# A change to a kernel

A Trainium2 kernel in Tile. Each change is traced through the code before it is run; then its result is given, and at the end why.

## The inputs

From the reference program:

~~~python
D_MODEL = 1024
BATCH = 1
SEQ = 512
DEPTH = 1
N_MEM = 256
HEAD_DIM = 64
NSA_HEADS = 8
NSA_KV_HEADS = 2
NSA_GROUP = NSA_HEADS // NSA_KV_HEADS
NSA_WIDTH = NSA_HEADS * HEAD_DIM
KV_WIDTH = NSA_KV_HEADS * HEAD_DIM
RWKV_HEADS = 8
RWKV_WIDTH = RWKV_HEADS * HEAD_DIM
MIX_WIDTH = NSA_WIDTH + RWKV_WIDTH
CMP_LEN = 32
CMP_STRIDE = 16
CMP_HIDDEN = 256
SEL_BLOCK = 64
SEL_TOP = 16
WINDOW = 512
Q_BLOCK = 128
DECAY_LORA = 64
AAA_LORA = 64
GATE_LORA = 128
N_BUCKETS = 32
MAX_DISTANCE = 2048
XATTN_HEADS = 4
XATTN_HEAD = D_MODEL // XATTN_HEADS
D_FF = -(-(8 * D_MODEL) // (3 * 256)) * 256
RMS_EPS = 1e-6
LNX_EPS = 64e-5
FORCE_SCORE = 1e4
NEG_SCORE = -1e9
NSA_SIZES = (NSA_WIDTH,) + (KV_WIDTH,) * 6 + (NSA_HEADS * 3,)
RWKV_SIZES = (RWKV_WIDTH,) * 3 + (DECAY_LORA, AAA_LORA, GATE_LORA)
NSA_COLS = sum(NSA_SIZES)
RWKV_COLS = sum(RWKV_SIZES)
IN_COLS = NSA_COLS + RWKV_COLS
kernel_name = 'hybrid_nsa_rwkv7_block'
~~~

The reference program's inputs, by name, type and shape:

~~~text
x: float32 [1, 512, 1024]
mem: float32 [1, 256, 1024]
rel_bias: float32 [32, 8]
norm_f_g: float32 [1024]
norm_mix_g: float32 [1, 1024]
w_in: float32 [1, 1024, 3096]
nsa_gate_b: float32 [1, 24]
cmp_pe_k: float32 [1, 32, 64]
cmp_pe_v: float32 [1, 32, 64]
cmp_k_w1: float32 [1, 2048, 256]
cmp_k_b1: float32 [1, 256]
cmp_k_w2: float32 [1, 256, 64]
cmp_v_w1: float32 [1, 2048, 256]
cmp_v_b1: float32 [1, 256]
cmp_v_w2: float32 [1, 256, 64]
rwkv_mu: float32 [1, 1792]
rwkv_w0: float32 [1, 512]
rwkv_w_up: float32 [1, 64, 512]
rwkv_a0: float32 [1, 512]
rwkv_a_up: float32 [1, 64, 512]
rwkv_g_up: float32 [1, 128, 512]
rwkv_k_k: float32 [1, 512]
rwkv_k_a: float32 [1, 512]
rwkv_r_k: float32 [1, 8, 64]
rwkv_lnx_w: float32 [1, 512]
rwkv_lnx_b: float32 [1, 512]
w_out: float32 [1, 1024, 1024]
norm_x_g: float32 [1, 1024]
norm_mem_g: float32 [1, 1024]
w_q_x: float32 [1, 1024, 1024]
w_kv_x: float32 [1, 1024, 2048]
w_o_x: float32 [1, 1024, 1024]
norm_ffn_g: float32 [1, 1024]
w_gate: float32 [1, 1024, 2816]
w_up: float32 [1, 1024, 2816]
w_down: float32 [1, 2816, 1024]
~~~

## The kernel

This version passes the check below. Parts that the changes do not touch are left out, as marked.

~~~python
import math
from contextlib import ExitStack
import numpy as np
import concourse.bass as bass
import concourse.tile as tile
from concourse import mybir
F32 = mybir.dt.float32
F32R = mybir.dt.float32r
AF = mybir.ActivationFunctionType
ALU = mybir.AluOpType
D = 1024
T = 512
NM = 256
DFF = 2816
NF = DFF // 128
KD = D // 128
RW0 = 1304
CW = -0.5 * math.exp(-0.5)
NQ, NT, NU = 26, 10, 4
C_ID, C_TRI, C_BONE, C_CEN, C_MASK, C_VAL = 0, 128, 256, 384, 512, 640
def _constants():
    p = np.arange(128)
    same = (p[:, None] // 64) == (p[None, :] // 64)
    ident = np.eye(128)
    tri = same & (p[:, None] <= p[None, :])
    bone = same * 1.0
    cen = ident - bone / 64.0
    s = p[:, None] % 64
    c = p[None, :]
    mask = np.where(c < 64, s < c, s <= c - 64)
    val = (p[:, None] >= 31) * 1.0
    cst = np.concatenate([ident, tri, bone, cen, mask, val], axis=1).astype(np.float32)
    dist = np.arange(640) - 127
    n = np.maximum(dist, 0)
    nf = np.maximum(n, 1).astype(np.float32)
    large = 16 + (np.log(nf / np.float32(16)) / math.log(2048 / 16) * 16).astype(np.int32)
    bucket = np.where(n < 16, n, np.minimum(large, 31))
    oneh = np.zeros((33, 640), np.float32)
    live = dist >= 0
    oneh[bucket[live], np.arange(640)[live]] = 1.0
    oneh[32, ~live] = 1.0
    return cst, oneh
INV_LAG, CH_LAG = 28.0, 1.4
ADJ, MUL = {}, {}
class Threads:
    def __init__(self, mark, **pools):
        self.clock, self.q, self.ev, self.n, self.mark = 0.0, [], {}, 0, mark
        self.pools = pools
    def add(self, prio, name, gen, at=0.0):
        self.q.append([prio, self.n, max(at, self.clock), None, gen, name, 0])
        self.n += 1
    def done(self, ev, lag=0.0):
        self.ev[ev] = self.clock + lag
    def fits(self, t):
        return t[3] is None or (isinstance(t[3], dict) and all(self.pools[p] >= n for p, n in t[3].items()))
    def free(self, **kw):
        for p, n in kw.items():
            self.pools[p] += n
    def run(self):
        while self.q:
            for t in self.q:
                if isinstance(t[3], str) and t[3] in self.ev:
                    t[2], t[3] = max(t[2], self.ev[t[3]]) + ADJ.get(t[5].split()[0] + ":%d" % t[6], 0.0), None
            live = [t for t in self.q if self.fits(t)]
            assert live, (self.pools, [(t[5], t[6], t[3]) for t in self.q])
            ready = [t for t in live if t[2] <= self.clock]
            if not ready:
                self.clock = min(t[2] for t in live)
                continue
            t = min(ready, key=lambda t: (t[0], t[1]))
            if t[3]:
                for p, n in t[3].items():
                    self.pools[p] -= n
                t[3] = None
            self.mark(t[5] + ":%d" % t[6])
            t[6] += 1
            try:
                y = next(t[4])
            except StopIteration:
                self.q.remove(t)
                continue
            if isinstance(y, (str, dict)):
                t[3] = y
            else:
                t[2] = self.clock + y * MUL.get(t[5].split()[0], 1.0) + ADJ.get(t[5].split()[0] + ":%d" % t[6], 0.0)
def _body(ctx, tc, I, out, dbg=None, upto=99, mark=lambda s: None):
    nc = tc.nc
    V, A, G, PE = nc.vector, nc.scalar, nc.gpsimd, nc.tensor
    ps1 = bass.MemoryType.PSUM
    cp = ctx.enter_context(tc.tile_pool(name="cp", bufs=1))
    pp = ctx.enter_context(tc.tile_pool(name="pp", bufs=1))
    qp = ctx.enter_context(tc.tile_pool(name="qp", bufs=1, space=ps1))
    dp = ctx.enter_context(tc.tile_pool(name="dp", bufs=1, space=bass.MemoryType.DRAM))
    cnt = [0]
    def nm(s):
        cnt[0] += 1
        return f"{s}_{cnt[0]}"
    def mk(tag, bufs):
        def f(shape=(128, 512), dt=F32, n=tag):
            return pp.tile(list(shape), dt, tag=tag, bufs=bufs, name=nm(n))
        return f
    def mkp(tag, bufs, w=512):
        def f(shape=None, n=tag):
            return qp.tile(list(shape or (128, w)), F32, tag=tag, bufs=bufs, name=nm(n))
        return f
    tX = mk("XN", 2)
    tQ = mk("Q", NQ)
    tT = mk("T", NT)
    tU = mk("U", NU)
    tI = mk("WI", 1)
    tW = mk("W", 2)
    tH = mk("WH", 2)
    tL = mk("WL", 2)
    t5 = mk("s512", 5)
    t1 = mk("s1k", 5)
    tS = mk("st", 12)
    pA, pB, pC, pD, pS = mkp("A", 2), mkp("B", 2), mkp("C", 1), mkp("D", 1), mkp("S", 2)
    v32 = lambda t: t.bitcast(F32)
    th = Threads(mark, Q=NQ - 7, T=NT, U=NU)
    def small(shape, n):
        return cp.tile(list(shape), F32, tag=nm(n), name=nm(n))
    def after(ins, first):
        tc.add_manual_dep(ins.ins, first.ins.name,
                          mybir.DependencyInfo(mybir.DependencyClass.NoSync, mybir.DependencyReason.DATA), reason="order")
        return ins
    last = [None]
    def pin(ins, cost):
        if last[0] is not None:
            after(ins, last[0])
        last[0] = ins
        th.clock += cost
        return ins
    def free(ap):
        n = 1
        for d in ap.shape[1:]:
            n *= d
        return n
    def mm(o, l, r, start, stop):
        m, n = free(l), free(r)
        if l.dtype == F32R:
            c = (0.055 if m <= 64 else 0.107) if n <= 128 else n * 0.000422
        elif m <= 32:
            c = 0.04
        elif m <= 64:
            c = max(0.08, n * 0.0009 + 0.02)
        else:
            c = max(0.214, n * 0.00168)
        return pin(PE.matmul(o, lhsT=l, rhs=r, start=start, stop=stop, skip_group_check=True), c)
    def tr(o, i, idn):
        return pin(PE.transpose(o, i, idn), 0.109 if i.shape[0] > 64 else 0.056)
    def D_(name, ap):
        if dbg is not None and name in dbg:
            nc.sync.dma_start(dbg[name], ap)
    def bcast(src, n, off=0, parts=128):
        return bass.AP(tensor=src.tensor, offset=src.offset + off, ap=[[0, parts], [1, n]])
    mark("params")
    def gain(n):
        g = tQ([128, 1024], n="gain")
        return g, A.dma_start(g, bcast(I[n], 1024))
    xt = [tQ([128, 1024], n="x") for _ in range(4)]
    cst = small([128, 641], "cst")
    x_load = lambda i: nc.sync.dma_start(xt[i], I["x"][0, i * 128:(i + 1) * 128, :])
    x_load(0)
    gmix, _ = gain("norm_mix_g")
    x_load(1)
    A.dma_start(cst, I["cst"])
    x_load(2)
    x_load(3)
    ident, tri = cst[:, 0:128], cst[:, 128:256]
    bones, cen, mask2 = cst[:, 256:384], cst[:, 384:512], cst[:, 512:640]
    valid0 = cst[:, 640:641]
    rows = tT([70, 128], n="rows")
    plist = [("rwkv_mu", 14), ("rwkv_k_k", 4), ("rwkv_k_a", 4), ("rwkv_r_k", 4),
             ("rwkv_a0", 4), ("rwkv_lnx_w", 4), ("rwkv_lnx_b", 4),
             ("cmp_pe_k", 16), ("cmp_pe_v", 16)]
    off = {}
    r0 = 0
    for n, k in plist:
        off[n] = r0
        r0 += k
    pcol = small([128, 70], "pcol")
    col = lambda n, k: pcol[:, off[n] + k:off[n] + k + 1]
    omu, oka, ha0, kst = small([128, 14], "omu"), small([128, 4], "oka"), small([128, 4], "ha0"), small([128, 2], "kst")
    bones_r = cp.tile([128, 128], F32R, tag="bones_r", name="bones_r")
    G.memset(kst[:, 0:1], -0.5)
    G.memset(kst[:, 1:2], 64e-5)
    mhalf = kst[:, 0:1]
    def param_loads():
        for n, k in plist:
            a = I[n][0]
            if len(a.shape) == 2:
                a = a.rearrange("a b -> (a b)")
            nc.sync.dma_start(rows[off[n]:off[n] + k, :], a.rearrange("(k p) -> k p", p=128))
        nc.sync.dma_start(aup[64:128, :], I["rwkv_a_up"][0])
        nc.sync.dma_start(wup[0:64, :], I["rwkv_w_up"][0])
        nc.sync.dma_start(wup[64:65, :], I["rwkv_w0"])
        nc.sync.dma_start(gb, bcast(I["nsa_gate_b"], 24))
    def params():
        pt = pB(n="pt")
        tr(pt[:, :70], rows, ident[:70, :70])
        V.tensor_copy(pcol, pt[:, :70])
        V.tensor_scalar(omu, pcol[:, 0:14], -1.0, 1.0, op0=ALU.mult, op1=ALU.add)
        V.tensor_scalar(oka, pcol[:, off["rwkv_k_a"]:off["rwkv_k_a"] + 4], -1.0, 1.0, op0=ALU.mult, op1=ALU.add)
        V.tensor_scalar(ha0, pcol[:, off["rwkv_a0"]:off["rwkv_a0"] + 4], 0.5, None, op0=ALU.mult)
        V.tensor_copy(bones_r, bones)
    def rstd(x):
        sq, ss = [tT(n="sq") for _ in range(2)], tS([128, 2], n="ss")
        A.activation(sq[0], x[:, 0:512], AF.Square, accum_out=ss[:, 0:1])
        V.tensor_tensor_reduce(out=sq[1], in0=x[:, 512:1024], in1=x[:, 512:1024], scale=1.0, scalar=D * 1e-6,
                               op0=ALU.mult, op1=ALU.add, accum_out=ss[:, 1:2])
        V.tensor_scalar(ss[:, 0:1], ss[:, 0:1], ss[:, 1:2], 1.0 / D, op0=ALU.add, op1=ALU.mult)
        G.tensor_tensor(ss[:, 1:2], ss[:, 0:1], mhalf, op=ALU.pow)
        return ss[:, 1:2]
    def scaled(x, g, keep):
        r = rstd(x)
        ys = []
        for h in range(2):
            hs = slice(h * 512, h * 512 + 512)
            y = tT(n="xs") if keep else x[:, hs]
            if h == 0:
                V.scalar_tensor_tensor(y, x[:, hs], r, g[:, hs], op0=ALU.mult, op1=ALU.mult)
            else:
                A.activation(y, x[:, hs], AF.Copy, scale=r)
                G.tensor_tensor(y, y, g[:, hs], op=ALU.mult)
            ys.append(y)
        return ys
    def flip(ys, dst):
        for h in range(2):
            p = pB([128, 4, 128], n="tr")
            for k in range(4):
                tr(p[:, k], ys[h][:, k * 128:(k + 1) * 128], ident)
            for z, (H, L) in enumerate(dst(h)):
                n = H.shape[1]
                split(H, L, p[:, z * n:z * n + n])
            yield 0
    def norm_tile(x, g, dst, keep):
        ys = scaled(x, g, keep)
        th.free(T=2)
        yield 4.0
        yield from flip(ys, dst)
    def split(H, L, src, eng=None):
        A.copy(H, src)
        (eng or V).tensor_sub(L, src, v32(H))
    class Feat:
        def __init__(self, *HL):
            self.HL, self.per = HL, KD // len(HL)
        def h(self, k, sl=slice(None), z=0):
            return self.HL[k // self.per][z][:, k % self.per, sl]
        def l(self, k, sl=slice(None)):
            return self.h(k, sl, 1)
        def dst(self, i):
            sl = slice(i * 128, (i + 1) * 128)
            def f(h):
                if self.per == KD:
                    return [[x[:, h * 4:h * 4 + 4, sl] for x in self.HL[0]]]
                n = len(self.HL) // 2
                return [[x[:, :, sl] for x in p] for p in self.HL[h * n:h * n + n]]
            return f
    def qpair(n):
        t = tQ([128, 2, 512], F32R, n=n)
        return t[:, 0, :], t[:, 1, :]
    def wload(parts, kt, cols, dst=None, eng=None):
        w = tW([128, kt, cols], n="w")
        for sl, c0, s in parts:
            nc.sync.dma_start(w[sl, :, c0:c0 + s.shape[2]], s)
        h, l = dst or (tH([128, kt, cols], F32R, n="wh"), tL([128, kt, cols], F32R, n="wl"))
        split(h, l, w, eng)
        return h, l
    ALLP = slice(0, 128)
    def wcols(name, c0, n, k0=0, k1=KD):
        return I[name][0].rearrange("(k p) c -> p k c", p=128)[:, k0:k1, c0:c0 + n]
    def proj(p, W, xn, sl=slice(0, T)):
        WH, WL = W
        for k in range(KD):
            mm(p[:, sl], WH[:, k, :], xn.h(k, sl), k == 0, False)
            mm(p[:, sl], WH[:, k, :], xn.l(k, sl), False, False)
            mm(p[:, sl], WL[:, k, :], xn.h(k, sl), False, k == KD - 1)
            yield 0
    def bulk(items):
        W = items[0][0]()
        for n, (ld, run, *_) in enumerate(items):
            nxt = None
            if n + 1 < len(items):
                if len(items[n + 1]) > 2:
                    yield items[n + 1][2]
                nxt = items[n + 1][0]()
            yield from run(W)
            W = nxt
    def feat_item(parts, xn, fin, bank=None, need=None):
        def ld():
            return wload(parts, KD, 128)
        def run(W):
            p = (bank or pA)(n="pj")
            yield from proj(p, W, xn())
            if need:
                yield need
            fin(p)
        return ld, run
    def duo(xn, ev, one, two):
        def ld():
            return [wload(one[0], KD, 128), wload(two[0], KD, 128)]
        def run(W):
            p = [one[1](n="pj"), two[1](n="pj")]
            for h in range(2):
                for i in range(2):
                    yield f"{ev}{2 * h + i}"
                for z in range(2):
                    yield from proj(p[z], W[z], xn(), slice(h * 256, h * 256 + 256))
            for z, x in enumerate((one, two)):
                if len(x) > 3:
                    yield x[3]
                x[2](p[z])
# ... lines 313 to 315 left out
    def start():
        ys = [scaled(xt[i], gmix, False) for i in range(4)]
        yield 6.0
        for i in range(4):
            yield from flip(ys[i], xn.dst(i))
            th.done(f"xn{i}", 1.5)
            yield 1.0
        th.free(Q=5)
        params()
    def mix(p, m, o):
        tmp = tT(n="tmp")
        G.memset(tmp[:, 0:1], 0.0)
        A.activation(tmp[:, 1:512], p[:, 0:511], AF.Copy, scale=col("rwkv_mu", m))
        V.scalar_tensor_tensor(o, p, omu[:, m:m + 1], tmp, op0=ALU.mult, op1=ALU.add)
# ... lines 330 to 332 left out
    def lora_fin(p):
        mix(p, 12, wdad)
        G.memset(thd[64:65, :], 1.0)
        A.activation(thd[0:64, :], wdad[0:64, :], AF.Tanh)
        th.done("lora", 3.0)
    def gd_fin(p):
        mix(p, 13, sgd)
        A.activation(sgd, sgd, AF.Tanh, scale=0.5)
        G.tensor_scalar(sgd, sgd, 0.5, 0.5, op0=ALU.mult, op1=ALU.add)
    AR, AM, BKt, VT, rkv = {}, {}, {}, {}, {}
    oT = {}
    WC = small([128, 4, 8], "WC")
    def bsum(x, n, al):
        H, L = al(dt=F32R, n="bh"), al(dt=F32R, n="bl")
        split(H, L, x)
        yield 2.5
        p = pS(n=n)
        mm(p, bones_r, H, True, False)
        mm(p, bones_r, L, False, True)
        yield p
    def rkv_item(j, m):
        def fin(p):
            o = tT(n="rkv")
            mix(p, 4 * m + j, o)
            rkv[j, m] = o
            th.done(f"rkv{j}{m}", 2.0)
        return feat_item([(ALLP, 0, wcols("w_in", RW0 + 512 * m + j * 128, 128))], xn1, fin, need=dict(T=1))
    ndr = dp.tile([128, 32, 32], F32, name="ndr")
    ndv = ndr.rearrange("(h e j c) s t -> h e j s c t", h=2, e=2, j=4, c=8)
    bdr = dp.tile([4, 128, 512], F32, name="bdr")
    def rwkv_pair(j):
# ... lines 364 to 367 left out
        yield dict(T=2)
        p = pS(n="z")
        for i in range(4):
            mm(p[:, i * 128:(i + 1) * 128], thd[:, i * 128:(i + 1) * 128], wup[:, j * 128:(j + 1) * 128], True, True)
        tw = tT(n="thw")
        A.activation(tw, p, AF.Tanh, scale=0.5)
        p = pS(n="za")
        mm(p, aup[64:128, j * 128:(j + 1) * 128], wdad[64:128, :], True, True)
        av = tT(n="a")
# ... lines 377 to 379 left out
        yield 4.0
        p = pS(n="cum")
        for i in range(4):
            mm(p[:, i * 128:(i + 1) * 128], tw[:, i * 128:(i + 1) * 128], tri, True, True)
# ... lines 384 to 438 left out
        for e in range(2):
            am = tQ([128, 8, 128], n="AM")
            sl = slice(e * 64, e * 64 + 64)
            for hf in range(2):
                p = pB(n="sc")
                for c in range(4):
                    cc = hf * 4 + c
# ... lines 446 to 465 left out
        for e in range(2):
            p = pB(n="bkt")
            pv = p.rearrange("p (c d) -> p c d", c=8)
            for c in range(8):
# ... lines 470 to 475 left out
        if j == 0:
            yield dict(Q=2)
        p = pB(n="vt")
        pv = p.rearrange("p (c d) -> p c d", c=8)
        for c in range(8):
# ... lines 481 to 484 left out
        for hf in range(2):
# ... lines 486 to 490 left out
    def inverse():
# ... lines 492 to 503 left out
        ydr = dp.tile([128, 32, 32], F32, name="ydr")
        V.tensor_copy(nb[0:64], yb[0:64].rearrange("p s t -> p t s"))
        xdr = dp.tile([64, 32, 32], F32, name="xdr")
# ... lines 507 to 522 left out
        LT = {}
        for g in range(2):
            LT[g] = tU([128, 16, 32], n="LT")
            p = (pC, pS)[g](n="lt")
            pv = p.rearrange("p (b t) -> p b t", b=16)
            for jj in range(2):
# ... lines 529 to 536 left out
        for g in range(2):
            p = (pC, pS)[g](n="y12")
            pv = p.rearrange("p (b t) -> p b t", b=16)
            for jj in range(2):
# ... lines 541 to 549 left out
            yield 0
        th.add(0, "chain", chain(), th.clock + 1.0)
    HEADS = [(j, e, e * 64) for j in range(4) for e in range(2)]
    def chain():
        yield "vt"
        def own(q):
            p = pS([128, 2, 4, 64], n="zv")
            for c in (2 * q, 2 * q + 1):
                for j, e, o in HEADS:
                    r = slice(64 - o, 128 - o)
                    mm(p[o:o + 64, c % 2, j, :], AM[j][e][r, c, 0:64], VT[c // 4][r, c % 4, j, :], True, True)
            z = tU([128, 2, 4, 64], n="zv")
            A.copy(z, p)
            return z
        zv = own(0)
        yield CH_LAG
        p = pC([128, 2, 4, 64], n="ch")
        S = None
        for c in range(8):
# ... lines 569 to 571 left out
            if c > 0:
                for j, e, o in HEADS:
                    mm(p[o:o + 64, 0, j, :], AR[j][o:o + 64, c, 0:64], S[o:o + 64, j, :], True, True)
                Z = t1([128, 4, 64], n="Z")
                V.tensor_add(Z, p[:, 0], zv[:, c % 2])
                yield CH_LAG
            else:
                Z = zv[:, 0]
# ... lines 580 to 587 left out
            if c < 7:
# ... lines 589 to 591 left out
                if c == 0:
                    V.tensor_copy(Sn, p[:, 0])
                else:
                    G.tensor_tensor(Sn, S, WC[:, :, c:c + 1].broadcast_to([128, 4, 64]), op=ALU.mult)
                    V.tensor_add(Sn, p[:, 0], Sn)
# ... lines 597 to 601 left out
            S = Sn
            yield CH_LAG
        th.done("chain", 1.0)
        th.free(Q=16, U=4)
        yield dict(Q=1)
        gup = tQ([128, 512], n="gup")
        A.dma_start(gup, I["rwkv_g_up"][0])
        for j in range(4):
# ... lines 610 to 626 left out
            yield 6.0
            p = pS(n="g")
            mm(p, gup[:, j * 128:(j + 1) * 128], sgd, True, True)
            V.tensor_mul(rs, p, rs)
# ... lines 631 to 637 left out
    def cv_item(b):
        c0, pe = ((512, "cmp_pe_k"), (640, "cmp_pe_v"))[b]
        def fin(p):
# ... lines 641 to 647 left out
            for g in range(2):
                for par in range(2):
                    sl = slice(par * 64, par * 64 + 64)
                    s = (kv if par == g else kvs)[sl, :]
                    s = bass.AP(tensor=s.tensor, offset=s.offset + par, ap=[list(s.ap[0]), [2, 16], [16, 31]])
                    (V if par == g else G).tensor_tensor(bl[sl, :, g, 0:31], s, pec[sl].broadcast_to([64, 16, 31]), op=ALU.add)
            blks[b] = bl
            th.done(f"blk{b}", 8.0)
            th.free(T=2)
        return feat_item([(ALLP, 0, wcols("w_in", c0, 128))], xn1, fin, need=dict(Q=1, T=2))
    KK = []
    def k_item(br):
        def fin(p):
            if br == 0:
                KK.extend(tQ([128, 2, 512], F32R, n="K") for _ in range(2))
            split(KK[0][:, br, :], KK[1][:, br, :], p)
        return feat_item([(ALLP, 0, wcols("w_in", (768, 1024)[br], 128))], xn1, fin, need=None if br else dict(Q=2))
    Vt = []
    gates, gb = small([128, 4, 24], "gates"), small([128, 24], "gb")
    vacc = []
    def vg_item(k0, k1):
        def ld():
            return wload([(ALLP, 0, wcols("w_in", 896, 128, k0, k1)), (ALLP, 128, wcols("w_in", 1152, 152, k0, k1))], k1 - k0, 280)
        def run(W):
            WH, WL = W
            if k0 == 0:
                vacc.extend([pA(n="vg"), pA(n="vg"), pS(n="vg"), pS(n="vg")])
            for i in range(4):
                sl = slice(i * 128, i * 128 + 128)
# ... lines 677 to 695 left out
    def q_item(jp):
        def fin(p):
            H, L = qpair("q")
            A.activation(H, p, AF.Copy, scale=0.125)
            V.scalar_tensor_tensor(L, p, 0.125, v32(H), op0=ALU.mult, op1=ALU.subtract)
            qT[jp] = (H, L)
            th.done(f"q{jp}", 2.0)
        return feat_item([(ALLP, 0, wcols("w_in", jp * 64, 64)), (ALLP, 64, wcols("w_in", 256 + jp * 64, 64))], xn1, fin, need=dict(Q=1))
    Kc, VcB = [], small([64, 128], "VcB")
    cmph = []
    def cmp_item(q):
        def ld():
            w = tW([128, 2, 2, 256], n="w1")
            for b, n in enumerate(("cmp_k_w1", "cmp_v_w1")):
                nc.sync.dma_start(w[:, b], I[n][0].rearrange("(k p) c -> p k c", p=128)[:, q * 2:q * 2 + 2, :])
            return w
        def run(w):
            if q == 0:
                yield "blk0"
                yield "blk1"
                cmph.append(pD(n="cmph"))
            for k in range(2):
                kt = q * 2 + k
# ... lines 719 to 726 left out
    def compress():
# ... lines 728 to 745 left out
        yield 7.0
        pt = pB(n="ht")
        for k in range(2):
            tr(pt[:, k * 128:k * 128 + 128], hb[:, k * 128:k * 128 + 128], ident)
        hT = tT([128, 2, 128], n="hT")
        A.copy(hT.rearrange("p a b -> p (a b)"), pt[:, 0:256])
        Kc.extend(cp.tile([128, 64], F32R, tag=f"Kc{z}", name=f"Kc{z}") for z in range(2))
# ... lines 753 to 755 left out
        yield 1.0
        pk = pB(n="kc")
        for g in range(2):
            for k in range(2):
# ... lines 760 to 769 left out
    udr = dp.tile([8, 640], F32, name="udr")
    def bias():
# ... lines 772 to 778 left out
        for h in range(2):
            p = pB(n="ub")
            mm(p[0:8, 0:320], rb, oh[:, h * 320:h * 320 + 320], True, True)
            V.tensor_copy(ub[:, h * 320:h * 320 + 320], p[0:8, 0:320])
# ... lines 783 to 785 left out
    def bt_load(jp):
        b = tQ([128, 2, 512], n="Bt")
        for a in range(2):
            s = udr[4 * a + jp:4 * a + jp + 1, :]
            A.dma_start(b[:, a, :], bass.AP(tensor=s.tensor, offset=s.offset, ap=[[1, 128], [1, 512]]))
        BT[jp] = b
    def unit(u):
        jp, i = u // 4, u % 4
        yield dict(T=4 if i < 2 else 6)
        n, ncm = 128 * (i + 1), 8 * i + 7
        qs = slice(i * 128, i * 128 + 128)
        Bt = BT[jp]
        qH, qL = qT[jp]
        KH, KL = KK
        mx, sm = tS([128, 2, 3], n="mx"), tS([128, 2, 3], n="sm")
        pc = t5([128, 64], n="pc")
        G.memset(pc, 0.0)
        pcs = pB(n="pcs")
        mm(pcs[:, 0:64], qH[:, qs], Kc[0], True, False)
        mm(pcs[:, 0:64], qH[:, qs], Kc[1], False, False)
        mm(pcs[:, 0:64], qL[:, qs], Kc[0], False, True)
        for a in range(2):
            cs = slice(a * 32, a * 32 + ncm)
            V.tensor_tensor_reduce(out=pc[:, cs], in0=pcs[:, cs], in1=Bt[:, a, 128 * i + 96::-16], scale=-1.0, scalar=3e38,
                                   op0=ALU.add, op1=ALU.min, accum_out=mx[:, a, 0:1])
            A.activation(pc[:, cs], pc[:, cs], AF.Exp, bias=mx[:, a, 0:1], scale=-1.0, accum_out=sm[:, a, 0:1])
        ST = []
        for a in range(2):
            sl = slice(a * 64, a * 64 + 64)
            if i < 2:
                f = pS(n="ps")[:, 0:2 * n].rearrange("p (a b) -> p a b", a=2)
                regs = [(f, slice(0, 2))]
                f = [f[:, 0], f[:, 1]]
            else:
                f = [pS(n="ps")[:, 0:n] for _ in range(2)]
                regs = [(f[b], slice(b, b + 1)) for b in range(2)]
            for o, bs in regs:
                kh, kl = KH[sl, bs, 0:n], KL[sl, bs, 0:n]
                mm(o, qH[sl, qs], kh, True, False)
                mm(o, qH[sl, qs], kl, False, False)
                mm(o, qL[sl, qs], kh, False, True)
            if i < 2:
                s2 = tT([128, 2, n], n="S")
                s2 = [s2[:, 0], s2[:, 1]]
            else:
                s2 = [tT([128, n], n="S") for _ in range(2)]
            for br in range(2):
                s = s2[br]
                V.tensor_tensor_reduce(out=s, in0=f[br], in1=Bt[:, a, n - 1::-1], scale=-1.0, scalar=3e38,
                                       op0=ALU.add, op1=ALU.min, accum_out=mx[:, a, br + 1:br + 2])
                A.activation(s, s, AF.Exp, bias=mx[:, a, br + 1:br + 2], scale=-1.0,
                             accum_out=sm[:, a, br + 1:br + 2])
                ST.append(s)
            if a == 0 and i >= 2:
                yield 0.5 + 0.0026 * n
        V.reciprocal(sm.rearrange("p a b -> p (a b)"), sm.rearrange("p a b -> p (a b)"))
        gv = gates[:, i, :].rearrange("p (a r) -> p a r", a=2)[:, :, 3 * jp:3 * jp + 3]
        V.tensor_mul(sm, sm, gv)
        if i == 0:
            V.tensor_scalar(sm[:, :, 0], sm[:, :, 0], valid0, None, op0=ALU.mult)
        V.tensor_tensor(pc.rearrange("p (a c) -> p a c", a=2), pc.rearrange("p (a c) -> p a c", a=2),
                        sm[:, :, 0:1].broadcast_to([128, 2, 32]), op=ALU.mult)
        for br in range(2):
            for a in range(2):
                s = ST[a * 2 + br]
                (G if br == 1 and a == 0 else V).tensor_scalar(s, s, sm[:, a, br + 1:br + 2], None, op0=ALU.mult)
        th.done(f"s{u}", 0.5)
        if i == 3:
            th.free(Q=2 if jp < 3 else 4)
        yield 3.0 + 0.004 * n
        if i > 0:
            yield f"pv{jp}"
        else:
            if not oTset[0]:
                oTset[0] = True
            if jp > 0:
                yield f"o{jp - 1}"
            PVb[jp] = pD(n="pv")
        pv = PVb[jp]
        pt = pB(n="pct")
        tr(pt[0:64, 0:128], pc, ident)
        pcT = t5([64, 128], n="pcT")
        V.tensor_copy(pcT, pt[0:64, 0:128])
        def scores_T(brs):
            r = []
            for a in range(2):
                pt = pB(n="pt")
                m = 0
                for br in brs:
                    for k in range(i + 1):
                        tr(pt[:, m:m + 128], ST[a * 2 + br][:, k * 128:k * 128 + 128], ident)
                        m += 128
                w = tT([128, m], n="PT")
                if a == 0:
                    A.copy(w, pt[:, 0:m])
                else:
                    V.tensor_copy(w, pt[:, 0:m])
                r.append(w)
            return r
        for brs in ([(0, 1)] if i < 2 else [(0,), (1,)]):
            PT = scores_T(brs)
            th.free(T=2)
            yield 0.7 + 0.0012 * n
            if brs[0] == 0:
                mm(pv[:, qs], VcB, pcT, i == 0, False)
                if i == 0:
                    th.done(f"pv{jp}")
            m = 0
            for br in brs:
                for k in range(i + 1):
                    for a in range(2):
                        mm(pv[a * 64:a * 64 + 64, qs], Vt[0][:, k, br * 128 + a * 64:br * 128 + a * 64 + 64],
                           PT[a][:, m:m + 128], False, br == 1 and k == i)
                    m += 128
            if brs[0] == 0 and i >= 2:
                pass
        th.free(T=2)
        th.done(f"u{u}")
        if i == 3:
            if jp == 3:
                th.free(Q=1)
            yield dict(Q=1)
            oT[jp] = qpair("oT")
            split(*oT[jp], pv)
            th.done(f"o{jp}", 1.5)
    def attention():
        yield "Kc"
        for u in range(16):
            if u % 4 == 0:
                yield f"q{u // 4}"
                if u == 0:
                    yield dict(Q=1)
                    bt_load(0)
                if u < 12:
                    yield dict(Q=1)
                    bt_load(u // 4 + 1)
            if u >= 2:
                yield f"u{u - 2}"
            th.add(2, "attention", unit(u), th.clock)
            yield f"s{u}"
    mn, kx, vx, mt, kxt = [], {}, {}, [], [None]
    def mem_load(dep):
        tmp = tX([128, 3, 1024], n="mem")
        gm = tmp[:, 2]
        after(nc.sync.dma_start(gm, bcast(I["norm_mem_g"], 1024)), dep)
        for i in range(2):
            mt.append(tmp[:, i])
            after(nc.sync.dma_start(mt[i], I["mem"][0, i * 128:(i + 1) * 128, :]), dep)
        m2 = tX([128, 2, KD, 256], F32R, n="mn")
        mn.append(Feat([m2[:, 0], m2[:, 1]]))
        for i in range(2):
            yield dict(T=2)
            yield from norm_tile(mt[i], gm, mn[0].dst(i), False)
        kxt[0] = tX([128, KD, 2, 256], F32R, n="kx")
        th.done("mn", 1.5)
    def kx_item(k):
        def ld():
            return wload([(ALLP, 0, wcols("w_kv_x", k * 128, 128))], KD, 128)
        def run(W):
            yield "mn"
            p = pA(n="kx")
            WH, WL = W
            o = p[:, 0:256]
            for d in range(KD):
                h, l = mn[0].h(d), mn[0].l(d)
                mm(o, WH[:, d, :], h, d == 0, False)
                mm(o, WH[:, d, :], l, False, False)
                mm(o, WL[:, d, :], h, False, d == KD - 1)
                yield 0
            kx[k] = (kxt[0][:, k, 0, :], kxt[0][:, k, 1, :])
            split(kx[k][0], kx[k][1], o)
        return ld, run
    vxa = {}
    def vx_item(hf, q):
        def ld():
            return wload([(ALLP, 0, wcols("w_kv_x", 1024 + hf * 512, 512, q * 2, q * 2 + 2))], 2, 512)
        def run(W):
            yield "mn"
            h, w = W
            if q == 0:
                vxa[hf] = [pA(n="vx") for _ in range(2)]
            for k2 in range(2):
                k = q * 2 + k2
                for i in range(2):
                    sl = slice(i * 128, i * 128 + 128)
                    xh, xl = mn[0].h(k, sl), mn[0].l(k, sl)
                    o = vxa[hf][i]
                    mm(o, xh, h[:, k2], k == 0, False)
                    mm(o, xh, w[:, k2], False, False)
                    mm(o, xl, h[:, k2], False, k == KD - 1)
                yield 0
            if q == 3:
                yield dict(Q=2)
                for i in range(2):
                    vx[i, hf] = qpair("vx")
                    split(*vx[i, hf], vxa[hf][i])
        return ld, run
    xr, acc = [], {}
    def wout_item(hf, q):
        cs = slice(hf * 512, hf * 512 + 512)
        wv = I["w_out"][0]
        def ld():
            if q < 2:
                parts = [(slice(a * 64, a * 64 + 64), 0,
                          wv[a * 256 + q * 128:a * 256 + q * 128 + 128, cs].rearrange("(k d) c -> d k c", d=64)) for a in range(2)]
            else:
                parts = [(ALLP, 0, wcols("w_out", hf * 512, 512, q * 2, q * 2 + 2))]
            return wload(parts, 2, 512)
        def run(W):
            h, w = W
            if hf == 0:
                for k2 in range(2):
                    yield f"o{q * 2 + k2}"
            if q == 0:
                acc[hf] = [pA(n="acc"), pA(n="acc"), pS(n="acc"), pS(n="acc")] if hf == 0 else \
                    [pB(n="acc"), pB(n="acc"), pC(n="acc"), pD(n="acc")]
            for k2 in range(2):
                k = q * 2 + k2
                for i in range(4):
                    sl = slice(i * 128, i * 128 + 128)
                    o = acc[hf][i]
                    mm(o, oT[k][0][:, sl], h[:, k2], k == 0, False)
                    mm(o, oT[k][0][:, sl], w[:, k2], False, False)
                    mm(o, oT[k][1][:, sl], h[:, k2], False, k == KD - 1)
                    yield 0
            if q == 3:
                for i in range(4):
                    V.tensor_add(xr[i][:, cs], acc[hf][i], xr[i][:, cs])
                    if hf == 1:
                        D_(f"x1_{i}", xr[i])
                if hf == 1:
                    th.free(Q=8)
                    for i in range(4):
                        th.done(f"x1_{i}", 0.8 * (i + 1))
        return ld, run
    def xr_load(dep):
        for i in range(4):
            xr.append(tQ([128, 1024], n="xr"))
            after(nc.sync.dma_start(xr[i], I["x"][0, i * 128:(i + 1) * 128, :]), dep)
    def norm_all(name, f, g, ev, done):
        name.append(f)
        for i in range(4):
            def one(i=i):
                yield f"{ev}_{i}"
                yield dict(T=4)
                yield from norm_tile(xr[i], g, f.dst(i), True)
                th.free(T=2)
                th.done(f"{done}{i}", 1.5)
            th.add(1, "norm", one(), th.clock)
        th.free(Q=0)
    xn2, xq, ox = [], {}, {}
    def xq_fin(k):
        def fin(p):
            H, L = xq[k] = qpair("xq")
            A.activation(H, p, AF.Copy, scale=1.0 / 16)
            V.scalar_tensor_tensor(L, p, 1.0 / 16, v32(H), op0=ALU.mult, op1=ALU.subtract)
            if k == 1:
                th.free(Q=1)
            if k == 7:
                th.free(Q=8)
            if k % 2 == 1:
                th.add(1, "xatt", xhead(k // 2), th.clock + 2.0)
        return fin
    def xq_part(k):
        return [(ALLP, 0, wcols("w_q_x", k * 128, 128))]
    def xhead(hx):
        P4 = []
        yield dict(T=2)
        for i in range(4):
            sl = slice(i * 128, i * 128 + 128)
            ps = pS(n="xs")[:, 0:256]
            for d in range(2):
                xh, xl = xq[hx * 2 + d]
                kh, kl = kx[hx * 2 + d]
                mm(ps, xh[:, sl], kh, d == 0, False)
                mm(ps, xh[:, sl], kl, False, False)
                mm(ps, xl[:, sl], kh, False, d == 1)
            st = tS([128, 2], n="st")
            V.tensor_reduce(st[:, 0:1], ps, axis=mybir.AxisListType.X, op=ALU.max, negate=True)
            if i % 2 == 0:
                pr2 = tT([128, 2, 256], n="xp")
            pr = pr2[:, i % 2, :]
            A.activation(pr, ps, AF.Exp, bias=st[:, 0:1], accum_out=st[:, 1:2])
            V.reciprocal(st[:, 1:2], st[:, 1:2])
            V.tensor_scalar(pr, pr, st[:, 1:2], None, op0=ALU.mult)
            P4.append(pr)
            if i > 0:
                yield 1.2
        th.free(Q=2)
        yield 2.5
        yield dict(T=4)
        PT = []
        for m in range(2):
            pt = pB(n="xpt")
            for i in range(4):
                tr(pt[:, i * 128:i * 128 + 128], P4[i][:, m * 128:m * 128 + 128], ident)
            H, L = tT(dt=F32R, n="xpH"), tT(dt=F32R, n="xpL")
            split(H, L, pt)
            PT.append((H, L))
        th.free(T=2)
        yield 2.0
        for d in range(2):
            po = pS(n="xo")
            hf, c0 = (hx * 256 + d * 128) // 512, (hx * 256 + d * 128) % 512
            for m in range(2):
                vh, vl = vx[m, hf]
                ph_, pl_ = PT[m]
                cs = slice(c0, c0 + 128)
                mm(po, vh[:, cs], ph_, m == 0, False)
                mm(po, vh[:, cs], pl_, False, False)
                mm(po, vl[:, cs], ph_, False, m == 1)
            if d == 1:
                th.free(T=4)
            yield dict(Q=1)
            ox[hx * 2 + d] = qpair("ox")
            split(*ox[hx * 2 + d], po)
            th.done(f"ox{hx * 2 + d}", 1.8)
            if hx == 3 and d == 1:
                th.free(Q=4)
            yield 0
    wo1 = []
    def wo_item(hf, q):
        cs = slice(hf * 512, hf * 512 + 512)
        def ld():
            if hf == 1:
                dst = tuple(tQ([128, 2, 512], F32R, n="wo") for _ in range(2))
                wo1.append(dst)
            return wload([(ALLP, 0, wcols("w_o_x", hf * 512, 512, q * 2, q * 2 + 2))], 2, 512, dst if hf else None)
        def run(W):
            h, w = W
            if hf == 1 and q < 3:
                return
            if q == 0:
                acc[2] = [pA(n="acc"), pA(n="acc"), pC(n="acc"), pD(n="acc")]
            if hf == 0:
                for k2 in range(2):
                    k = q * 2 + k2
                    yield f"ox{k}"
                    for i in range(4):
                        sl = slice(i * 128, i * 128 + 128)
                        o = acc[2][i]
                        mm(o, ox[k][0][:, sl], h[:, k2], k == 0, False)
                        mm(o, ox[k][0][:, sl], w[:, k2], False, False)
                        mm(o, ox[k][1][:, sl], h[:, k2], False, k == KD - 1)
                        yield 0
                if q == 3:
                    for i in range(4):
                        V.tensor_add(xr[i][:, cs], acc[2][i], xr[i][:, cs])
                return
            for i in range(4):
                sl = slice(i * 128, i * 128 + 128)
                o = (pS if i % 2 else pB)(n="acc")
                for k in range(KD):
                    wh, wl = wo1[k // 2][0][:, k % 2], wo1[k // 2][1][:, k % 2]
                    mm(o, ox[k][0][:, sl], wh, k == 0, False)
                    mm(o, ox[k][0][:, sl], wl, False, False)
                    mm(o, ox[k][1][:, sl], wh, False, k == KD - 1)
                    yield 0
                V.tensor_add(xr[i][:, cs], o, xr[i][:, cs])
                D_(f"x2_{i}", xr[i])
                th.done(f"x2_{i}", 0.8)
            th.free(Q=16)
        return (ld, run, dict(Q=2)) if hf else (ld, run)
    xn3, hid = [], {}
    pgs = {}
    def ffn_part(f, up):
        return [(ALLP, 0, wcols("w_up" if up else "w_gate", f * 128, 128))]
    def gate_fin(f):
        return lambda p: pgs.__setitem__(f, p)
    def up_fin(f):
        def fin(p):
            pg = pgs[f]
            t = tT(n="th")
            A.activation(t, pg, AF.Tanh, scale=0.5)
            V.scalar_tensor_tensor(t, t, 1.0, pg, op0=ALU.add, op1=ALU.mult)
            V.scalar_tensor_tensor(t, t, 0.5, p, op0=ALU.mult, op1=ALU.mult)
            hid[f] = qpair("hid")
            split(*hid[f], t)
            th.done(f"hid{f}", 5.0)
            if f == 0:
                th.free(Q=1)
        return fin
    NR = 4
    wdr, gf = [], []
    def down_item(k):
        def ld():
            src = I["w_down"][0, k * 128:k * 128 + 128, :].rearrange("p (o c) -> p o c", o=1)
            dst = None
            if k >= NF - NR:
                if not wdr:
                    wdr.extend(tX([128, NR, 1024], F32R, n="wdr") for _ in range(2))
                z = k - NF + NR
                dst = (wdr[0][:, z:z + 1], wdr[1][:, z:z + 1])
            return wload([(ALLP, 0, src)], 1, 1024, dst)
        def step(o, k, i, hf, h, w):
            sl, cs = slice(i * 128, i * 128 + 128), slice(hf * 512, hf * 512 + 512)
            mm(o, hid[k][0][:, sl], h[:, cs], k == 0, False)
            mm(o, hid[k][0][:, sl], w[:, cs], False, False)
            mm(o, hid[k][1][:, sl], h[:, cs], False, k == NF - 1)
        def run(W):
            h, w = W
            if k == 0:
                acc[3] = [pA(n="acc"), pA(n="acc"), pB(n="acc"), pB(n="acc"), pS(n="acc"), pS(n="acc"), pC(n="acc"), pD(n="acc")]
                yield "hid20"
            if k < NF - NR:
                for i in range(4):
                    for hf in range(2):
                        step(acc[3][2 * i + hf], k, i, hf, h[:, 0], w[:, 0])
                        yield 0
                th.free(Q=1)
            elif k == NF - 1:
                yield "hid21"
                for i in range(4):
                    for hf in range(2):
                        for z in range(NR):
                            step(acc[3][2 * i + hf], NF - NR + z, i, hf, wdr[0][:, z], wdr[1][:, z])
                            yield 0
                        cs = slice(hf * 512, hf * 512 + 512)
                        V.tensor_add(xr[i][:, cs], acc[3][2 * i + hf], xr[i][:, cs])
                    r = rstd(xr[i])
                    for hf in range(2):
# ... lines 1207 to 1210 left out
    def call(f, need=None):
        def run(W):
            if need:
                yield need
            f()
        return (lambda: None), run
    def wait(ev):
        def run(W):
            yield ev
        return (lambda: None), run
    def spawn_pair(j):
        return call(lambda: th.add(1, f"pair {j}", rwkv_pair(j), th.clock))
    dep = {}
    def note(n):
        return call(lambda: dep.__setitem__(n, last[0]))
    items = [duo(xn1, "xn", ([(ALLP, 0, wcols("w_in", RW0 + 1536, 128))], pA, lora_fin),
                 ([(ALLP, 0, wcols("w_in", RW0 + 1664, 128))], pA, gd_fin))]
    for j in (0, 1):
        items += [spawn_pair(j)] + [rkv_item(j, m) for m in (1, 0, 2)]
# ... lines 1230 to 1240 left out
    items += [call(lambda: th.add(4, "mem", mem_load(last[0]), th.clock))]
    items += [kx_item(k) for k in range(8)] + [wait("chain")] + [vx_item(0, q) for q in range(4)]
    items += [call(lambda: xr_load(last[0]), dict(Q=4))]
    items += [wout_item(hf, q) for hf in range(2) for q in range(4)]
    def x_norm():
        g, i = gain("norm_x_g")
        after(i, last[0])
        f = Feat(*[[tQ([128, 2, T], F32R, n="xn") for _ in range(2)] for _ in range(4)])
        norm_all(xn2, f, g, "x1", "xn2")
    items += [call(x_norm, dict(Q=9))] + [vx_item(1, q) for q in range(4)]
    items += [duo(lambda: xn2[0], "xn2", (xq_part(0), pA, xq_fin(0), dict(Q=1)), (xq_part(1), pA, xq_fin(1), dict(Q=1)))] + \
        [feat_item(xq_part(k), lambda: xn2[0], xq_fin(k), need=dict(Q=1)) for k in range(2, 8)] + [wo_item(0, q) for q in range(4)] + [wo_item(1, q) for q in range(4)]
    def f_norm():
        g, i = gain("norm_ffn_g")
        after(i, last[0])
        f = Feat([tX([128, KD, T], F32R, n="xn") for _ in range(2)])
        norm_all(xn3, f, g, "x2", "xn3")
    k = len(items) - 1
    items.insert(k, call(f_norm, dict(Q=1)))
    def gf_load():
        g, i = gain("norm_f_g")
        after(i, last[0])
        gf.append(g)
    fx = lambda: xn3[0]
    items += [duo(fx, "xn3", (ffn_part(0, 0), pA, gate_fin(0)), (ffn_part(0, 1), pC, up_fin(0), dict(Q=1)))]
    for f in range(1, NF):
        items += [feat_item(ffn_part(f, 0), fx, gate_fin(f)), feat_item(ffn_part(f, 1), fx, up_fin(f), (pC, pD)[f % 2], dict(Q=1))]
    items += [down_item(k) for k in range(2)] + [call(gf_load, dict(Q=1))] + [down_item(k) for k in range(2, NF)]
    def main():
        first = items[0][0]()
        param_loads()
        items[0] = (lambda: first, items[0][1])
        yield 0
        yield from bulk(items)
# ... lines 1275 to 1278 left out
_INS = ['x', 'mem', 'rel_bias', 'norm_f_g', 'norm_mix_g', 'w_in', 'nsa_gate_b', 'cmp_pe_k', 'cmp_pe_v',
# ... lines 1280 to 1284 left out
def kernel(**inputs):
# ... lines 1286 to 1292 left out
    for name, a in given.items():
        arrays[f"in_{name}_dram"] = a
        args[name] = nc.dram_tensor(f"in_{name}_dram", a.shape, mybir.dt.from_np(a.dtype), kind="ExternalInput").ap()
    out = nc.dram_tensor("out_0_dram", (1, T, D), F32, kind="ExternalOutput").ap()
# ... lines 1297 to 1302 left out
~~~

## The check

Each version is built for the chip and then run in the instruction-level simulator with its race detector on. The run must end, and the outputs must be finite and agree with the reference within bounds. A version can fail by a data race, a semaphore race, a deadlock, NaN or inf, wrong values, a read of memory that it has not written, or a refusal by the build. The simulator fills memory that was never written with NaN and refuses most reads of bytes that still belong to an earlier tile. Tile gives a tile its slot at its first write; tiles of one tag take their slots in the order in which the code first writes them, while other ready work may be reordered; a deadlock over slots is found when the kernel is built.

## Change 1, to the kernel above

~~~diff
--- before.py
+++ after.py
@@ -997,8 +997,7 @@
                 for k2 in range(2):
                     yield f"o{q * 2 + k2}"
             if q == 0:
-                acc[hf] = [pA(n="acc"), pA(n="acc"), pS(n="acc"), pS(n="acc")] if hf == 0 else \
-                    [pB(n="acc"), pB(n="acc"), pC(n="acc"), pD(n="acc")]
+                acc[hf] = [b(n="acc") for b in ((pA, pA, pC, pB) if hf == 0 else (pS, pS, pD, pB))]
             for k2 in range(2):
                 k = q * 2 + k2
                 for i in range(4):
~~~

### Trace

1. The single hunk, in `wout_item.run` at `q == 0`, changes tags only. For `hf == 0` the accumulators move from A,A,S,S to A,A,C,B. For `hf == 1` they move from B,B,C,D to S,S,D,B. Every tile stays [128,512] F32, one 2 KiB bank. The comprehension variable is `b`, and `n="acc"` is kept.

2. Names and shapes. `for b in (...)` runs over the closures `pA, pC, pB, pS, pD`. Each is called immediately, so no late binding arises, and `wout_item` has no other `b`. `mkp` passes `tag=tag` explicitly, so the variable name does not choose the tag. Tags A2+B2+C1+D1+S2 still total 8 banks, which is all of PSUM.

3. Does the emission order change? `Threads.run` picks by clock, priority and the counters Q, T, U. `mm` costs depend on dtype and free sizes. No PSUM tag enters any of these, so the emitted order is identical, and `pin` chains PE instructions in that order. The question left is whether some PE instruction emitted while an accumulator is open needs a slot that the accumulator now holds.

4. Window of `acc[0]`. It opens at q=0 after `yield "o0"`; its first writes are k=0, i=0..3 with `start` = `k == 0`. It closes at q=3 after k=7 with `V.tensor_add(xr[i][:, cs], acc[hf][i], ...)`. In between come waits on `o1` through `o7`, so other threads may emit. The earlier version held both S slots here. Any S tile first written after both were held would have sat ahead of the closing matmuls in the PE chain and never got a slot. Since that version builds, the unit score halves (`pS(n="ps")`) and the chain's `pS(n="g")` are emitted before then.

5. What may still be emitted is the tail of the last units: `pct`, then `scores_T`, then products into `pv`. These use B for transposes and D for the already open `pv`. For u=15, i=3: `tr(pt[0:64, 0:128], pc, ident)` is followed by `V.tensor_copy(pcT, ...)`. Then for a=0 four transposes fill `pt` (m=512) and `A.copy(w, pt[:, 0:m])` drains it; a=1 is drained by `V.tensor_copy`. The same happens for `brs=(1,)`.

6. Can these live on one B slot while `acc[0][3]` holds the other? Each `pt` is written and drained with no `yield` between, and its drain needs only its own transposes and a slot for the copy (T, or s512 for `pcT`). The next `pt` waits for that drain, not for a later PE instruction. The slot comes from those free at first write, so the open accumulator is not demanded. The tail serialises but progresses. `o3` follows from `split(*oT[jp], pv)`, which reads D, and `acc[0]` no longer needs S and takes no D.

7. Is C free for `acc[0][2]`? Its earlier users include chain `p = pC(...)` and the inverse. `wait("chain")` stands in `items` before the output projection, and `th.done("chain")` follows the c=7 trip. Parts of `chain` and `inverse` are left out. The printed tail takes S for `g`, emitted before the window by step 4; what the unseen tail lines allocate cannot be read.

8. Could the memory thread want B? `flip` takes one B tile per half and drains it through `split` before `yield 0`. `kx_item` waits on `mn`, set after both flips, and all `kx_item`s precede this projection. Finished by then.

9. Window of `acc[1]`. It opens after the hf=0 q=3 item. By then `o3` and `o7` have passed, so `pv` in D has its last reader emitted, and the S tiles have readers emitted. S0, S1 and D free without any later matmul. B: `acc[0][3]` may still await its add, but the second slot has only drained transposes, and no cycle exists either way. `x_norm`, which adds B users, comes after hf=1 q=3, where the adds read all four banks.

10. Accumulation. Each accumulator owns a whole bank, with start at k=0 and stop at `KD - 1`. The Trainium skill's PSUM page says a first matmul clears written bits over its whole 2 KiB bank; no other open group shares one, even B's two slots being distinct banks. VectorE's add takes one PSUM input and one SBUF input, which is legal.

11. Later reuse. `vx_item(1, 0)` takes A,A after `acc[0]`'s adds; norm flips take B after `acc[1]`'s add; xhead takes S likewise. Each waits on a VectorE read already emitted, with Tile ordering PE write after that read.

12. Weighing: the riskiest access is `acc[0][3]` in B beside the attention tail's transposes. It is closed by `A.copy(w, pt[:, 0:m])` / `V.tensor_copy(w, pt[:, 0:m])` draining each before the next. No fault is found in printed lines; the forecast is a pass, with a slot deadlock the residual risk.

Verdict before the run: it passes the check (chance of passing: 90 in 100).

### Result

The version passed the check.

## Why change 1 passed

A near version deadlocked:

~~~text
DeadlockException: Deadlock detected!
Tile wh_760_4304 (needed by I-4306, InstTensorCopy from kernel.py::242) is waiting for a slot of tag 'WH' of pool 'pp' (bufs=2); all of that tag's slots are held by wh_720_4163, wh_727_4178.
Tile g_733_4201 (needed by I-4202, InstMatmult from kernel.py::148) is waiting for a slot of tag 'S' of pool 'qp' (bufs=2); all of that tag's slots are held by acc_731_4184, acc_732_4185.
Tile w_782_4441 (needed by I-4442, InstDMACopy from kernel.py::265) is waiting for a slot of tag 'W' of pool 'pp' (bufs=2); all of that tag's slots are held by w_759_4302, w_779_4411.
[cut]
~~~

From that version to this one:

~~~diff
--- before.py
+++ after.py
@@ -42,5 +42,5 @@
     return cst, oneh
 INV_LAG, CH_LAG = 28.0, 1.4
-ADJ, MUL = {}, {"chain":1.5}
+ADJ, MUL = {}, {}
 class Threads:
     def __init__(self, mark, **pools):
@@ -998,6 +998,5 @@
                     yield f"o{q * 2 + k2}"
             if q == 0:
-                acc[hf] = [pA(n="acc"), pA(n="acc"), pS(n="acc"), pS(n="acc")] if hf == 0 else \
-                    [pB(n="acc"), pB(n="acc"), pC(n="acc"), pD(n="acc")]
+                acc[hf] = [b(n="acc") for b in ((pA, pA, pC, pB) if hf == 0 else (pS, pS, pD, pB))]
             for k2 in range(2):
                 k = q * 2 + k2
~~~

Rule: a tile keeps its slot until its last access, and `pin` chains every PE instruction in emission order. An accumulator opened at `q == 0` stays open through k=7, so a tile first written inside that window must find a slot outside those held.

The near version shows this on tag S. `acc_731_4184` and `acc_732_4185` held both slots while `g_733_4201`, from the chain's `p = pS(n="g")`, needed one. The accumulators close only on later matmuls, chained behind g's matmul, and projection steps also wait on `o` events. The WH and W waits likely follow from this.

Two differing places bear on it. `MUL` with `"chain":1.5` stretched the chain's yields, which likely moved g inside the window; with `{}` it comes earlier, and the kernel before this change passed with A,A,S,S. The new tags `(pA, pA, pC, pB)` leave both S slots free in that window, so S cannot be blocked by these holders. The `MUL` hunk alone turns the near version into the kernel before this change, which passes, so it is enough by itself; the tag hunk was not run alone against the near version.

The new weak place is tag B, left with one slot. It holds because every `pt` in `scores_T` is drained by `A.copy(w, pt[:, 0:m])` or `V.tensor_copy(w, pt[:, 0:m])` with no yield between. C is free once the chain loop has ended, behind `wait("chain")`, and `pv` alone keeps D until `split(*oT[jp], pv)`.

On a chip. No chip run of this version is shown, and a pass in the simulator leaves that open.

The trace in hindsight. The forecast was right. Step 6 decided it, with step 3: no emission time depends on a PSUM tag, and the B transposes drain one at a time.

Step 4 is false in a detail: "It opens at q=0 after `yield "o0"`" and "waits on `o1` through `o7`". The loop yields `o0` and `o1` before `acc[hf]` is made, so the waits left inside are `o2` to `o7`. Its placing of g and the score tiles before the window was inferred from the earlier pass, not from a count of the schedule; the near version shows that g's place depends on chain timing.

Step 7 rested partly on left-out lines of `chain` and `inverse`. The pass settles for the build that C and the single B slot suffice.

To carry over. When long-lived PSUM accumulators move to other tags under a pinned PE order, list each tile first written before they close, and check that its tag keeps a slot that drains without a later matmul.
